# A change to a kernel

A Trainium2 kernel in Tile for eight cores. Each change is traced through the code before it is run; then its result is given, and at the end why.

## The inputs

From the reference program:

~~~python
D_MODEL = 2048
BATCH = 1
SEQ = 1024
DEPTH = 1
PE_DIM = 256
MIX_WIDTH = D_MODEL
ML_WIDTH = MIX_WIDTH // 2
ML_HEADS = 4
ML_DV = ML_WIDTH // ML_HEADS
ML_DQK = ML_DV // 2
ML_QK = ML_HEADS * ML_DQK
ML_CONV = 4
ML_CHUNK = 64
HG_WIDTH = MIX_WIDTH - ML_WIDTH
HG_EXPAND = 128
HG_HEADS = HG_WIDTH // HG_EXPAND
HG_DV = HG_WIDTH // HG_HEADS
HG_FDIM = HG_HEADS * HG_EXPAND
HG_CHUNK = 64
EPS = 1e-6
SPLIT_SIZES = (ML_QK, ML_QK, ML_WIDTH, ML_WIDTH, ML_WIDTH, ML_HEADS, ML_HEADS,
               HG_FDIM, HG_FDIM, HG_WIDTH, HG_WIDTH)
IN_COLS = sum(SPLIT_SIZES)
kernel_name = "hymba_mlstm_hgrn2_block"
_drawn_inputs = setup_float32
def setup_float32(seed: int = 0) -> dict:
    key = jax.random.key(0)
    ks = jax.random.split(key, 16)
    f32 = jnp.float32
    nrm = lambda k, shape, s: jax.random.normal(k, shape, f32) * s
    x = jax.random.normal(ks[0], (BATCH, SEQ, D_MODEL), f32)
    p = jax.random.normal(ks[1], (DEPTH, BATCH, SEQ, PE_DIM), f32)
    norm_w = 1.0 + nrm(ks[2], (DEPTH, D_MODEL), 0.05)
    w_in = nrm(ks[3], (DEPTH, D_MODEL, IN_COLS), D_MODEL ** -0.5)
    conv_w = nrm(ks[4], (DEPTH, ML_CONV, 2 * ML_QK), ML_CONV ** -0.5)
    conv_b = nrm(ks[5], (DEPTH, 2 * ML_QK), 0.02)
    ml_b_i = nrm(ks[6], (DEPTH, ML_HEADS), 0.1)
    ml_b_f = jnp.linspace(3.0, 6.0, ML_HEADS, dtype=f32)[None, :] + nrm(ks[7], (DEPTH, ML_HEADS), 0.1)
    ml_norm_w = 1.0 + nrm(ks[8], (DEPTH, ML_WIDTH), 0.05)
    hg_lb = nrm(ks[9], (DEPTH + 1, HG_FDIM), 0.1)
    hg_norm_w = 1.0 + nrm(ks[10], (DEPTH, HG_WIDTH), 0.05)
    w_out = nrm(ks[11], (DEPTH, MIX_WIDTH, D_MODEL), MIX_WIDTH ** -0.5)
    pe_norm_w = 1.0 + nrm(ks[12], (DEPTH, D_MODEL), 0.05)
    w_pg = nrm(ks[13], (DEPTH, D_MODEL, D_MODEL), D_MODEL ** -0.5)
    w_pe = nrm(ks[14], (DEPTH, PE_DIM, D_MODEL), PE_DIM ** -0.5)
    final_norm_w = 1.0 + nrm(ks[15], (D_MODEL,), 0.05)
    return {"x": x, "p": p, "norm_w": norm_w, "w_in": w_in, "conv_w": conv_w,
            "conv_b": conv_b, "ml_b_i": ml_b_i, "ml_b_f": ml_b_f, "ml_norm_w": ml_norm_w,
            "hg_lb": hg_lb, "hg_norm_w": hg_norm_w, "w_out": w_out, "pe_norm_w": pe_norm_w,
            "w_pg": w_pg, "w_pe": w_pe, "final_norm_w": final_norm_w}
def setup_float32(seed=0):
    import zlib
    import numpy as np
    out = dict(_drawn_inputs(seed))
    spreads = {}
    factors = {'conv_b': 8.0,
     'ml_b_i': 200.0,
     'ml_norm_w': 6.327,
     'hg_norm_w': 3.356,
     'pe_norm_w': 27.984}
    for name, (base, spread) in spreads.items():
        noise = np.random.default_rng([zlib.crc32(name.encode()), seed]).standard_normal(out[name].shape)
        drawn = base * np.exp(spread * noise) if base else spread * noise
        out[name] = __import__('jax').numpy.asarray(drawn.astype(out[name].dtype))
    for name, factor in factors.items():
        out[name] = (out[name] * factor).astype(out[name].dtype)
    return out
def setup_inputs():
    return {k: jnp.asarray(v).astype(jnp.bfloat16) for k, v in setup_float32(0).items()}
~~~

## The kernel

This version passes the check below. Lines that stand in the diff are not repeated here, as marked.

~~~python
import numpy as np
import ml_dtypes
import concourse.bass as bass
import concourse.tile as tile
from concourse import mybir
from concourse.libnrt import PhysicalAddress, get_dma_mask_from_physical, logical_to_physical_core_id
BF = mybir.dt.bfloat16
F32 = mybir.dt.float32
I32 = mybir.dt.int32
AF = mybir.ActivationFunctionType
OP = mybir.AluOpType
ALL = [list(range(8))]
EPS = 1e-6
# ... lines 14 to 19 stand in the diff
        "ml_b_i": (None, HEAD4),
        "ml_b_f": (None, HEAD4),
        "ml_norm_w": (None, CORE8),
        "hg_lb": (None, CORE8),
        "hg_norm_w": (None, CORE8),
    }
def _consts():
    t = np.arange(128)
    wm = np.zeros((128, NLV, 128), np.float32)
    mk = np.zeros((128, NLV, 128), np.float32)
    for l, h in enumerate(HALVES):
        for q in range(128):
            mid = (q // (2 * h)) * 2 * h + h
            if q < mid:
                wm[q + 1:mid, l, q] = 1.0
                mk[q, l, mid:mid + h] = 1.0
            else:
                wm[mid:q + 1, l, q] = 1.0
    wm[:, 7, :] = (t[:, None] <= t[None, :])
    mk[:, 7, :] = np.eye(128)
    us = (t[:, None] > t[None, :]).astype(np.float32)
    ident = np.eye(128, dtype=np.float32)
    bfc = np.concatenate([wm.reshape(128, -1), mk.reshape(128, -1), us, ident], axis=1)
    comb = ((t[:, None] % 64) == (t[None, :] % 64)).astype(np.float32)
    big = np.where(t[:, None] <= t[None, :], 0.0, 1e30).astype(np.float32)
    fc = np.concatenate([ident, comb, big], axis=1).astype(np.float32)
    return bfc.astype(ml_dtypes.bfloat16), fc
def kernel(tc, ins, outs):
    from contextlib import ExitStack
    with ExitStack() as es:
        _kernel(tc, ins, outs, es)
def _kernel(tc, ins, outs, es):
    nc = tc.nc
    V, S, T, P, G = nc.vector, nc.scalar, nc.tensor, nc.sync, nc.gpsimd
# ... lines 54 to 64 stand in the diff
        return wk.tile([128, n], dt, name=name, tag="wk")
    def f5(name):
# ... lines 67 to 84 stand in the diff
    IDB = cb[:, 2176:2304]
# ... lines 86 to 121 stand in the diff
    G.dma_start(out=vr[40:41, :], in_=ins["conv_b"][:, bass.ds(hd * 128, 128)])
# ... lines 123 to 137 stand in the diff
        it = sb.tile([128, n], I32, name=name + "_i", tag=name + "_i")
        y = sb.tile([128, n], F32, name=name + "_y", tag=name + "_y")
        t = sb.tile([128, n], F32, name=name + "_t", tag=name + "_t")
        V.tensor_scalar(out=it[:], in0=x.bitcast(I32), scalar1=1, scalar2=None, op0=OP.arith_shift_right)
        V.tensor_scalar(out=y[:].bitcast(I32), in0=it[:], scalar1=-1.0, scalar2=float(0x5F3759DF),
                        op0=OP.mult, op1=OP.add)
        for _ in range(3):
            V.tensor_tensor(out=t[:], in0=y[:], in1=y[:], op=OP.mult)
            V.tensor_tensor(out=t[:], in0=t[:], in1=x, op=OP.mult)
# ... lines 147 to 192 stand in the diff
    V.memset(qkp[:, :, 0:4], 0.0)
    Sf = cp.tile([128, 128], F32, name="Sf")
    Cf = cp.tile([128, 256], F32, name="Cf")
    mub = cp.tile([128, 6], F32, name="mub")
# ... lines 197 to 256 stand in the diff
        V.tensor_scalar(out=kt[:], in0=m1[:], scalar1=-1.0, scalar2=1.0, op0=OP.mult, op1=OP.add)
        tp = wkt(f"ktp{w}", BF, 512)
        for c in range(4):
# ... lines 260 to 273 stand in the diff
                ex = wkt(f"ex{w}{c}{hf}")
                T.matmul(ex[:], lf[:, cs], WM[:, 512 * hf:512 * hf + 512], start=True, stop=True)
# ... lines 276 to 281 stand in the diff
                s4 = src[:].rearrange("p (b s h) -> p b s h", s=2, h=h)[:, :, side, :]
                V.tensor_tensor(out=f4, in0=f4, in1=s4, op=OP.mult)
        V.tensor_tensor(out=F[:, 7, :], in0=F[:, 7, :], in1=d["hq"][:], op=OP.mult)
# ... lines 285 to 291 stand in the diff
                    l = 4 * hf + j
                    if l < 7:
# ... lines 294 to 304 stand in the diff
                su = wkt(f"su{w}{c}")
                T.matmul(su[:, 0:128], kd[:, cs], vh, start=True, stop=True)
                if first:
                    V.tensor_copy(Sf[:], su[:, 0:128])
                else:
                    V.scalar_tensor_tensor(out=Sf[:], in0=Sf[:], scalar=dec[:, c:c + 1], in1=su[:, 0:128],
                                           op0=OP.mult, op1=OP.add)
# ... lines 312 to 329 stand in the diff
        V.tensor_scalar(out=gc[:, 0:4], in0=gt[:, :, 0], scalar1=gb[:, 0:1], scalar2=None, op0=OP.add)
# ... lines 331 to 336 stand in the diff
        V.scalar_tensor_tensor(out=gc[:, 4:8], in0=fa[:], scalar=0.0, in1=ab[:], op0=OP.min, op1=OP.subtract)
        ip = wkt(f"ip{w}")
        lp = wkt(f"lp{w}")
        for c in range(4):
            T.matmul(lp[:, 128 * c:128 * c + 128], gc[:, 4 + c:5 + c].to_broadcast([128, 128]), IDF, start=True, stop=True)
        for c in range(4):
            T.matmul(ip[:, 128 * c:128 * c + 128], gc[:, c:c + 1].to_broadcast([128, 128]), IDF, start=True, stop=True)
        br = f5(f"br{w}")
        V.tensor_tensor_scan(out=br[:], data0=lp[:], data1=cb[:, 0:512], initial=(0.0 if w == 0 else mub[:, 5:6]),
                             op0=OP.add, op1=OP.bypass)
        ar = f5(f"ar{w}")
        V.tensor_tensor(out=ar[:], in0=ip[:], in1=br[:], op=OP.subtract)
        mu = f5(f"mu{w}")
        if w == 1:
            V.tensor_copy(mub[:, 0:1], mub[:, 4:5])
        V.tensor_tensor_scan(out=mu[:], data0=ar[:], data1=ar[:], initial=mub[:, 0:1], op0=OP.max, op1=OP.max)
# ... lines 353 to 359 stand in the diff
        ec = sb.tile([128, 8], F32, name=f"ec{w}", tag="ec")
# ... lines 361 to 390 stand in the diff
            T.matmul(sp[:, cs], d["k"][:, cs], d["q"][:, cs], start=True, stop=True)
        pm = b5(f"pm{w}")
        V.tensor_tensor(out=pm[:], in0=sp[:], in1=db[:], op=OP.mult)
        num = ac.tile([128, 512], F32, name=f"num{w}", tag="num")
        den = ac.tile([128, 512], F32, name=f"den{w}", tag="den")
        for c in range(4):
# ... lines 397 to 406 stand in the diff
                T.matmul(cu[:, 0:128], kw[:, cs], vx[:, w, c, 128:256], start=True, stop=True)
                T.matmul(cu[:, 128:256], kw[:, cs], ones_b[:], start=True, stop=True)
                if first:
                    V.tensor_copy(Cf[:], cu[:, 0:256])
                else:
                    V.scalar_tensor_tensor(out=Cf[:], in0=Cf[:], scalar=ec[:, 4 + c:5 + c], in1=cu[:, 0:256],
                                           op0=OP.mult, op1=OP.add)
# ... lines 414 to 419 stand in the diff
        S.activation(out=da[:], in_=den[:], func=AF.Abs)
        V.tensor_tensor(out=da[:], in0=da[:], in1=em[:], op=OP.max)
        V.scalar_tensor_tensor(out=da[:], in0=da[:], scalar=128.0 * EPS, in1=da[:], op0=OP.mult, op1=OP.mult)
        ss = wkt(f"nss{w}")
        T.matmul(ss[:], ones_b[:], n2[:], start=True, stop=True)
        msg = sb.tile([128, 8, 128], BF, name=f"msg{w}", tag="msg")
        V.tensor_tensor(out=msg[:, :, 64:128], in0=r3(ss[:]), in1=r3(da[:]), op=OP.add)
        S.activation(out=msg[:, :, 0:64], in_=r3(num[:]), func=AF.Copy, scale=vc[:, 42:43])
# ... lines 428 to 439 stand in the diff
    def gates_act(w):
        d = st[w]
        sgg = b5(f"sgg{w}")
        S.activation(out=sgg[:], in_=d["gg"][:], func=AF.Sigmoid)
        sgo = b5(f"sgo{w}")
        S.activation(out=sgo[:], in_=d["go"][:], func=AF.Sigmoid)
        sgz = b5(f"sgz{w}")
        S.activation(out=sgz[:], in_=d["gz"][:], func=AF.Sigmoid)
        V.tensor_tensor(out=sgg[:], in0=sgg[:], in1=d["gg"][:], op=OP.mult)
        V.tensor_tensor(out=sgz[:], in0=sgz[:], in1=d["gz"][:], op=OP.mult)
        V.tensor_tensor(out=sgz[:], in0=sgz[:], in1=sgo[:], op=OP.mult)
# ... lines 451 to 460 stand in the diff
        mr = d["mr"]
# ... lines 462 to 502 stand in the diff
        P.dma_start(out=wpe[:], in_=ins["w_pe"][0].rearrange("(k p) c -> p k c", p=128))
        pt = wkt("pt", BF, 1024)
        for w in range(2):
            for k in range(2):
                T.transpose(pt[:, (2 * w + k) * 64:(2 * w + k) * 64 + 64], pn[:, w, 128 * k:128 * k + 128], IDB[0:64, 0:64])
        pT = cp.tile([128, 2, 2, 64], BF, name="pT")
        V.tensor_copy(pT[:].rearrange("p a b c -> p (a b c)"), pt[:, 0:256])
        for w in range(2):
            esb[w] = cp.tile([128, 1024], BF, name=f"esb{w}")
            for b in range(2):
                ps = pjt(f"pe{w}{b}")
                for k in range(2):
                    for h in range(2):
                        T.matmul(ps[64 * h:64 * h + 64, :], pT[:, w, k, :], wpe[:, k, 1024 * h + 512 * b:1024 * h + 512 * b + 512],
# ... lines 517 to 553 stand in the diff
            t4 = tp[:].rearrange("p (j s t) -> p j s t", j=4, s=2)
# ... lines 555 to 579 stand in the diff
            for arm in tc.SwitchCoreId([mybir.EngineType.Pool, mybir.EngineType.SP], n=512):
                rank = arm.logical % 8
                chip = arm.logical - rank
                dst = logical_to_physical_core_id(chip, arm.node_id_4)
                pa = PhysicalAddress.from_phys(dst, node_id=arm.node_id_4)
                mask = get_dma_mask_from_physical(int(arm) % 128, dst)
                c_.remote_dma(ea[rank], ob, remote_sem=c_.sems[0], pid=pa.pnc, routing_id=pa.rid, dma_engine_mask=mask)
                if rank == 0:
                    tot = 0
                    for o in range(8):
                        src = logical_to_physical_core_id(chip + o, arm.node_id_4)
                        tot += bin(get_dma_mask_from_physical(src, dst)).count("1")
# ... lines 592 to 615 stand in the diff
~~~

## The check

Each version is built for the chip and then run in the instruction-level simulator with its race detector on. The run must end, and the outputs must be finite and agree with the reference within bounds. A version can fail by a data race, a semaphore race, a deadlock, NaN or inf, wrong values, a read of memory that it has not written, or a refusal by the build. The simulator fills memory that was never written with NaN and refuses most reads of bytes that still belong to an earlier tile. Tile gives a tile its slot at its first write; tiles of one tag take their slots in the order in which the code first writes them, while other ready work may be reordered; a deadlock over slots is found when the kernel is built. The race detector takes semaphore waits and drains, with what follows from them, as order. Queue order serves between TensorE's matmuls and transposes, except in the row-tile case below; on another engine it does not order a compute instruction's write after an earlier compute instruction's read, whatever the distance. It also counts as data races, when nothing orders them, two engines on one PSUM bank and 32-partition quadrant, reads included; two matmuls from different row tiles of one tiling mode into one bank and quadrant; and two Pool instructions in which different Q7 cores both read or both write the same 16 partitions, the cores being counted from each operand's start partition. A wait on an engine's compute instruction covers its earlier compute instructions. Most reads of SBUF or PSUM bytes last written under another tensor's name are refused, padding included.

## Change 1, to the kernel above

~~~diff
--- before.py
+++ after.py
@@ -14,6 +14,7 @@
 NLV = 8
 HALVES = [64, 32, 16, 8, 4, 2, 1]
 CORE8 = ("core_a", "core_b", "hbm")
+WPG_ORDER = [4, 5, 6, 0, 1, 2, 3, 7, 8, 9, 14, 15, 10, 11, 12, 13]
 HEAD4 = ("core_a", "core_b")
 def input_shard_spec():
     return {
@@ -54,11 +55,13 @@
     cp = es.enter_context(tc.sbuf_pool(name="cp", bufs=1))
     wp = es.enter_context(tc.sbuf_pool(name="wp", bufs=1))
     sb = es.enter_context(tc.sbuf_pool(name="sb", bufs=1))
-    fr = es.enter_context(tc.sbuf_pool(name="fr", bufs=5))
-    bp = es.enter_context(tc.sbuf_pool(name="bp", bufs=8))
+    d2 = es.enter_context(tc.sbuf_pool(name="d2", bufs=2))
+    fr = es.enter_context(tc.sbuf_pool(name="fr", bufs=4))
+    bp = es.enter_context(tc.sbuf_pool(name="bp", bufs=9))
     pj = es.enter_context(tc.psum_pool(name="pj", bufs=2))
     wk = es.enter_context(tc.psum_pool(name="wk", bufs=3))
     ac = es.enter_context(tc.psum_pool(name="ac", bufs=1))
+    es.enter_context(tc.manual_schedule(engines={mybir.EngineType.Activation}))
     def pjt(name):
         return pj.tile([128, 512], F32, name=name, tag="pj")
     def wkt(name, dt=F32, n=512):
@@ -67,18 +70,19 @@
         return fr.tile([128, 512], F32, name=name, tag="f")
     def b5(name):
         return bp.tile([128, 512], BF, name=name, tag="b")
+    def lnexp():
+        S.preload_act_table_set("natural_log_exp_and_others")
     xT = [wp.tile([128, 16, 512], BF, name=f"xT{w}", tag=f"xT{w}") for w in range(2)]
     def load_xT(w, q):
         P.dma_start_transpose(out=xT[w][:, 4 * q:4 * q + 4, :],
                               in_=ins["x"][0, 512 * w:512 * w + 512, 512 * q:512 * q + 512])
-    load_xT(0, 0)
-    load_xT(0, 1)
+    for q in range(4):
+        load_xT(0, q)
     bfc, fcn = _consts()
     cb = cp.tile([128, bfc.shape[1]], BF, name="cb")
     cf = cp.tile([128, fcn.shape[1]], F32, name="cf")
     cb_d = nc.inline_tensor(bfc, name="cbd")
     cf_d = nc.inline_tensor(fcn, name="cfd")
-    S.dma_start(out=cb[:, 2048:2304], in_=cb_d[:, 2048:2304])
     WM = cb[:, 0:1024]
     MK = cb[:, 1024:2048]
     US = cb[:, 2048:2176]
@@ -86,36 +90,38 @@
     IDF = cf[:, 0:128]
     COMB = cf[:, 128:256]
     BIG = cf[:, 256:384]
+    S.dma_start(out=cb[:, 2048:2304], in_=cb_d[:, 2048:2304])
     NR = 44
     vr = cp.tile([NR, 128], BF, name="vr")
     G.dma_start(out=vr[0:16, :], in_=ins["norm_w"][0].rearrange("(k p) -> k p", p=128))
+    pid_s = S.partition_id()
+    wi = ins["w_in"][0].rearrange("(k p) c -> p k c", p=128)
+    win = {n: wp.tile([128, 16, 136 if n == "v" else 128], BF, name="w_" + n, tag="w_" + n)
+           for n in ("f", "hq", "i", "q", "k", "v", "g", "o", "z")}
+    def ldw(eng, pid, n):
+        src = {"f": pid * 128 + 5128, "hq": pid * 128 + 4104, "i": pid * 128 + 6152, "g": pid * 128 + 7176,
+               "v": pid * 128 + 1024, "o": pid * 128 + 2048, "z": pid * 128 + 3072,
+               "q": (pid // 2) * 128, "k": (pid // 2) * 128 + 512}[n]
+        eng.dma_start(out=win[n][:, :, 0:128], in_=wi[:, :, bass.ds(src, 128)])
+    ldw(S, pid_s, "f")
     pid_p = P.partition_id()
     pid_g = G.partition_id()
     hd = pid_g // 2
-    winf = wp.tile([128, 18560], BF, name="win", tag="win")
-    win = winf[:].rearrange("p (k c) -> p k c", k=16)
-    wi = ins["w_in"][0].rearrange("(k p) c -> p k c", p=128)
-    r8 = pid_p * 128
-    h4 = (pid_p // 2) * 128
-    CF, CI, CV, CG, CQ, CK, CH, CGG, CO, CZ = 0, 128, 256, 384, 392, 520, 648, 776, 904, 1032
-    def ldw(dst, src):
-        P.dma_start(out=win[:, :, dst:dst + 128], in_=wi[:, :, bass.ds(src, 128)])
-    ldw(CQ, h4)
-    load_xT(0, 2)
-    load_xT(0, 3)
-    ldw(CK, h4 + 512)
-    ldw(CF, r8 + 5128)
-    ldw(CI, r8 + 6152)
-    ldw(CV, r8 + 1024)
-    P.dma_start(out=win[:, :, CG:CG + 8], in_=wi[:, :, 4096:4104])
     S.dma_start(out=cf[:], in_=cf_d[:])
-    S.dma_start(out=cb[:, 0:2048], in_=cb_d[:, 0:2048])
-    ldw(CH, r8 + 4104)
+    ldw(P, pid_p, "hq")
+    ldw(P, pid_p, "i")
+    P.dma_start(out=cb[:, 0:2048], in_=cb_d[:, 0:2048])
+    ldw(P, pid_p, "q")
+    ldw(P, pid_p, "k")
+    ldw(P, pid_p, "v")
+    P.dma_start(out=win["v"][:, :, 128:136], in_=wi[:, :, 4096:4104])
+    ldw(P, pid_p, "g")
     for q in range(4):
         load_xT(1, q)
-    ldw(CGG, r8 + 7176)
-    ldw(CO, r8 + 2048)
-    ldw(CZ, r8 + 3072)
+    ldw(P, pid_p, "o")
+    ldw(P, pid_p, "z")
+    lbr = cp.tile([128, 2, 128], BF, name="lbr")
+    G.dma_start(out=lbr[:], in_=ins["hg_lb"][:, :].partition_broadcast(128))
     G.dma_start(out=vr[16:32, :], in_=ins["pe_norm_w"][0].rearrange("(k p) -> k p", p=128))
     G.dma_start(out=vr[32:36, :], in_=ins["conv_w"][0, :, bass.ds(hd * 128, 128)])
     G.dma_start(out=vr[36:40, :], in_=ins["conv_w"][0, :, bass.ds(hd * 128 + 512, 128)])
@@ -123,15 +129,10 @@
     G.dma_start(out=vr[41:42, :], in_=ins["conv_b"][:, bass.ds(hd * 128 + 512, 128)])
     G.dma_start(out=vr[42:43, :], in_=ins["ml_norm_w"][:, :])
     G.dma_start(out=vr[43:44, :], in_=ins["hg_norm_w"][:, :])
-    lbr = cp.tile([128, 2, 128], BF, name="lbr")
-    G.dma_start(out=lbr[:], in_=ins["hg_lb"][:, :].partition_broadcast(128))
     gbb = cp.tile([128, 2], BF, name="gbb")
     G.dma_start(out=gbb[:, 0:1], in_=ins["ml_b_i"][0].partition_broadcast(128))
     G.dma_start(out=gbb[:, 1:2], in_=ins["ml_b_f"][0].partition_broadcast(128))
     pid_v = V.partition_id()
-    xo = cp.tile([128, 2, 1024], BF, name="xo")
-    ones_f = cp.tile([128, 128], F32, name="ones_f")
-    V.memset(ones_f[:], 1.0)
     ones_b = cp.tile([128, 128], BF, name="ones_b")
     V.memset(ones_b[:], 1.0)
     def rsqrt_dve(x, n, name):
@@ -147,46 +148,58 @@
             V.tensor_scalar(out=t[:], in0=t[:], scalar1=-0.5, scalar2=1.5, op0=OP.mult, op1=OP.add)
             V.tensor_tensor(out=y[:], in0=y[:], in1=t[:], op=OP.mult)
         return y
+    lb = cp.tile([128, 128], F32, name="lb")
+    oml = cp.tile([128, 128], F32, name="oml")
+    def jkt(name):
+        return sb.tile([128, 128], F32, name=name, tag="jk")
+    lbd = jkt("lbd")
+    V.tensor_tensor(out=lbd[:], in0=lbr[:, 0, :], in1=lbr[:, 1, :], op=OP.subtract)
     vc = cp.tile([128, NR], F32, name="vc")
     vtp = wkt("vtp", BF, 1024)
     T.transpose(vtp[:, 0:16], vr[0:16, :], IDB[0:16, 0:16])
     V.tensor_copy(vc[:, 0:16], vtp[:, 0:16])
-    RRt = cp.tile([128, 2, 512], F32, name="RRt")
     RC = cp.tile([128, 2, 4], F32, name="RC")
-    RR = [RRt[:, w, :].rearrange("p (r t) -> p r t", r=8) for w in range(2)]
-    sqp = sb.tile([128, 2, 4, 512], BF, name="sqp", tag="F")
-    def row_stats(w):
-        stp = wkt(f"stp{w}")
+    RRt = [None, None]
+    RR = [None, None]
+    sqp = sb.tile([128, 2, 4, 512], BF, name="sqp", tag="p2")
+    def r3(ap):
+        return ap.rearrange("p (r t) -> p r t", r=8)
+    stp = [None, None]
+    def row_squares(w):
+        if w == 0:
+            stp[0] = wkt("stp0")
         for q in range(4):
             t = sqp[:, (q if w == 0 else min(q, 1)) % 2, :, :]
             S.activation(out=t, in_=xT[w][:, 4 * q:4 * q + 4, :], func=AF.Square)
             if w == 0:
                 for j in range(4):
-                    T.matmul(stp[:], ones_b[:], t[:, j, :], start=(q == 0 and j == 0), stop=(q == 3 and j == 3))
+                    T.matmul(stp[0][:], ones_b[:], t[:, j, :], start=(q == 0 and j == 0), stop=(q == 3 and j == 3))
             elif q:
                 G.tensor_tensor(out=sqp[:, 0, :, :], in0=sqp[:, 0, :, :], in1=t, op=OP.add)
             for k in range(4 * q, 4 * q + 4):
                 V.tensor_scalar(out=xT[w][:, k, :], in0=xT[w][:, k, :], scalar1=vc[:, k:k + 1], scalar2=None, op0=OP.mult)
+    def row_rinv(w):
         if w == 1:
+            stp[1] = wkt("stp1")
             for j in range(4):
-                T.matmul(stp[:], ones_b[:], sqp[:, 0, j, :], start=(j == 0), stop=(j == 3))
-        rr = RRt[:, w, :]
-        V.tensor_scalar(out=rr, in0=stp[:], scalar1=1.0 / 2048, scalar2=EPS, op0=OP.mult, op1=OP.add)
+                T.matmul(stp[1][:], ones_b[:], sqp[:, 0, j, :], start=(j == 0), stop=(j == 3))
+        RRt[w] = sb.tile([128, 512], F32, name=f"RR{w}", tag="RR")
+        RR[w] = r3(RRt[w][:])
+        rr = RRt[w][:]
+        V.tensor_scalar(out=rr, in0=stp[w][:], scalar1=1.0 / 2048, scalar2=EPS, op0=OP.mult, op1=OP.add)
+        lnexp()
         S.activation(out=rr, in_=rr, func=AF.Ln)
         S.activation(out=rr, in_=rr, func=AF.Exp, scale=-0.5)
-        jk = sb.tile([128, 128], F32, name=f"rj{w}", tag="jk")
+        jk = jkt(f"rj{w}")
         for c in range(4):
             V.scalar_tensor_tensor(out=jk[:], in0=rr[:, 128 * c:128 * c + 128], scalar=1.0, in1=IDF,
                                    op0=OP.mult, op1=OP.mult, accum_out=RC[:, w, c:c + 1])
-    row_stats(0)
+    row_squares(0)
+    row_rinv(0)
     T.transpose(vtp[:, 512:512 + NR], vr[:], IDB[0:NR, 0:NR])
     V.tensor_copy(vc[:, 16:NR], vtp[:, 512 + 16:512 + NR])
     gb = cp.tile([128, 2], F32, name="gb")
     V.tensor_copy(gb[:], gbb[:])
-    lb = cp.tile([128, 128], F32, name="lb")
-    oml = cp.tile([128, 128], F32, name="oml")
-    lbd = cp.tile([128, 128], F32, name="lbd")
-    V.tensor_tensor(out=lbd[:], in0=lbr[:, 0, :], in1=lbr[:, 1, :], op=OP.subtract)
     S.activation(out=lb[:], in_=lbd[:], func=AF.Sigmoid)
     S.activation(out=oml[:], in_=lbd[:], func=AF.Sigmoid, scale=-1.0)
     qkp = cp.tile([128, 2, 516], BF, name="qkp")
@@ -197,60 +210,83 @@
     V.memset(mub[:], 0.0)
     vx = cp.tile([128, 2, 4, 256], BF, name="vx")
     st = [dict() for _ in range(2)]
-    def proj_col(w, col, name):
+    def t512(name, dt=F32, tag=None):
+        return sb.tile([128, 512], dt, name=name, tag=tag or name)
+    def proj_col(w, n, name):
         ps = pjt(name)
         for k in range(16):
-            T.matmul(ps[:], win[:, k, col:col + 128], xT[w][:, k, :], start=(k == 0), stop=(k == 15))
+            T.matmul(ps[:], win[n][:, k, 0:128], xT[w][:, k, :], start=(k == 0), stop=(k == 15))
         return ps
-    def r3(ap):
-        return ap.rearrange("p (r t) -> p r t", r=8)
-    def t512(name, dt=F32, w=None, tag=None, bufs=None):
-        return sb.tile([128, 512], dt, name=name, tag=tag or name)
-    def phase1a(w):
-        d = st[w]
-        d["cv"] = [None, None]
-        d["sq"] = [None, None]
-        for i, col in enumerate((CQ, CK)):
-            ps = proj_col(w, col, f"pqk{w}{i}")
+    def proj_tok(w, n, name):
+        ps = pjt(name)
+        for c in range(4):
+            for k in range(16):
+                T.matmul(ps[:, 128 * c:128 * c + 128], xT[w][:, k, 128 * c:128 * c + 128], win[n][:, k, :],
+                         start=(k == 0), stop=(k == 15))
+        return ps
+    def proj_hg(w):
+        d = st[w]
+        ps = proj_tok(w, "f", f"pf{w}")
+        d["sg"] = t512(f"sg{w}", tag="sg")
+        for c in range(4):
+            S.activation(out=d["sg"][:, 128 * c:128 * c + 128], in_=ps[:, 128 * c:128 * c + 128], func=AF.Copy,
+                         scale=RC[:, w, c:c + 1])
+        ps = proj_col(w, "hq", f"phq{w}")
+        d["hq"] = d2.tile([128, 512], BF, name=f"hq{w}", tag="hq")
+        V.tensor_tensor(out=r3(d["hq"][:]), in0=r3(ps[:]), in1=RR[w], op=OP.mult)
+        ps = proj_tok(w, "i", f"pi{w}")
+        V.tensor_tensor(out=vx[:, w, :, 0:128], in0=ps[:].rearrange("p (c e) -> p c e", c=4),
+                        in1=RC[:, w, :].unsqueeze(2).to_broadcast([128, 4, 128]), op=OP.mult)
+    def proj_ml(w):
+        d = st[w]
+        for i, n in enumerate(("q", "k")):
+            ps = proj_col(w, n, f"pqk{w}{i}")
             if w == 1:
                 V.tensor_copy(qkp[:, i, 1:4], qkp[:, i, 513:516])
             V.tensor_tensor(out=r3(qkp[:, i, 4:516]), in0=r3(ps[:]), in1=RR[w], op=OP.mult)
             a = f5(f"cv{w}{i}")
             V.tensor_scalar(out=a[:], in0=qkp[:, i, 4:516], scalar1=vc[:, 35 + 4 * i:36 + 4 * i],
                             scalar2=vc[:, 40 + i:41 + i], op0=OP.mult, op1=OP.add)
+            o = d2.tile([128, 512], BF, name=f"qk{w}{i}", tag=f"qk{i}")
             for j in range(3):
-                V.scalar_tensor_tensor(out=a[:], in0=qkp[:, i, 1 + j:513 + j], scalar=vc[:, 32 + 4 * i + j:33 + 4 * i + j],
-                                       in1=a[:], op0=OP.mult, op1=OP.add)
-            s_ = f5(f"sqk{w}{i}")
-            S.activation(out=s_[:], in_=a[:], func=AF.Sigmoid)
-            o = t512(f"qk{w}{i}", BF, tag=f"qk{i}")
+                V.scalar_tensor_tensor(out=(a[:] if j < 2 else o[:]), in0=qkp[:, i, 1 + j:513 + j],
+                                       scalar=vc[:, 32 + 4 * i + j:33 + 4 * i + j], in1=a[:], op0=OP.mult, op1=OP.add)
+            d["qk"[i]] = o
+        d["gt"] = sb.tile([128, 4, 2], F32, name=f"gt{w}", tag="gt")
+        for h in range(2):
+            ps = pjt(f"pv{w}{h}")
+            p3 = ps[:, 0:272].rearrange("p (c e) -> p c e", c=2)
+            for c in range(2):
+                for k in range(16):
+                    T.matmul(ps[:, 136 * c:136 * c + 136], xT[w][:, k, 256 * h + 128 * c:256 * h + 128 * c + 128],
+                             win["v"][:, k, :], start=(k == 0), stop=(k == 15))
+            rc = RC[:, w, 2 * h:2 * h + 2].unsqueeze(2)
+            V.tensor_tensor(out=vx[:, w, 2 * h:2 * h + 2, 128:256], in0=p3[:, :, 0:128],
+                            in1=rc.to_broadcast([128, 2, 128]), op=OP.mult)
+            pg = p3[:, :, 128:136].rearrange("p c (g h) -> p c g h", g=2)[:, :, :, bass.ds(pid_v // 2, 1)]
+            V.tensor_tensor(out=d["gt"][:, 2 * h:2 * h + 2, :], in0=pg.rearrange("p c g o -> p c (g o)"),
+                            in1=rc.to_broadcast([128, 2, 2]), op=OP.mult)
+    def qk_act(w):
+        d = st[w]
+        for i in range(2):
+            o = d["qk"[i]]
+            s_ = b5(f"sqk{w}{i}")
+            S.activation(out=s_[:], in_=o[:], func=AF.Sigmoid)
             if i == 0:
-                V.tensor_tensor(out=o[:], in0=a[:], in1=s_[:], op=OP.mult)
+                V.tensor_tensor(out=o[:], in0=o[:], in1=s_[:], op=OP.mult)
             else:
-                V.scalar_tensor_tensor(out=o[:], in0=a[:], scalar=128.0 ** -0.5, in1=s_[:], op0=OP.mult, op1=OP.mult)
-            d["qk"[i]] = o
-        d["sg"] = f5(f"sg{w}")
-        d["gt"] = sb.tile([128, 4, 2], F32, name=f"gt{w}", tag="gt")
-        for c in range(4):
-            ps = pjt(f"pB{w}{c}")
-            for k in range(16):
-                T.matmul(ps[:, 0:392], xT[w][:, k, 128 * c:128 * c + 128], win[:, k, 0:392],
-                         start=(k == 0), stop=(k == 15))
-            rc = RC[:, w, c:c + 1]
-            S.activation(out=d["sg"][:, 128 * c:128 * c + 128], in_=ps[:, 0:128], func=AF.Sigmoid, scale=rc)
-            V.tensor_scalar(out=vx[:, w, c, 0:256], in0=ps[:, 128:384], scalar1=rc, scalar2=None, op0=OP.mult)
-            V.tensor_scalar(out=d["gt"][:, c, :], in0=ps[:, 384:392].rearrange("p (g h) -> p g h", g=2)[:, :, bass.ds(pid_v // 2, 1)].rearrange("p g o -> p (g o)"), scalar1=rc, scalar2=None, op0=OP.mult)
-        ps = proj_col(w, CH, f"phq{w}")
-        d["hq"] = t512(f"hq{w}", BF, tag="hq")
-        V.tensor_tensor(out=r3(d["hq"][:]), in0=r3(ps[:]), in1=RR[w], op=OP.mult)
+                V.scalar_tensor_tensor(out=o[:], in0=o[:], scalar=128.0 ** -0.5, in1=s_[:], op0=OP.mult, op1=OP.mult)
     def bc4(ap):
         return ap.unsqueeze(1).to_broadcast([128, 4, 128])
-    def hg(w):
+    def f_act(w):
+        S.activation(out=st[w]["sg"][:], in_=st[w]["sg"][:], func=AF.Sigmoid)
+    def hgA(w):
         d = st[w]
         m1 = d["sg"]
         m13 = m1[:].rearrange("p (c e) -> p c e", c=4)
-        V.tensor_tensor(out=m13, in0=d["sg"][:].rearrange("p (c e) -> p c e", c=4), in1=bc4(oml[:]), op=OP.mult)
+        V.tensor_tensor(out=m13, in0=m13, in1=bc4(oml[:]), op=OP.mult)
         V.tensor_tensor(out=m13, in0=m13, in1=bc4(lb[:]), op=OP.add)
+        lnexp()
         lf = b5(f"lf{w}")
         S.activation(out=lf[:], in_=m1[:], func=AF.Ln)
         kt = b5(f"kt{w}")
@@ -260,14 +296,9 @@
             T.transpose(tp[:, 128 * c:128 * c + 128], kt[:, 128 * c:128 * c + 128], IDB)
         hk = b5(f"hk{w}")
         S.copy(out=hk[:], in_=tp[:])
-        tl = wkt(f"tl{w}")
-        T.matmul(tl[:], US, lf[:], start=True, stop=True)
-        te = b5(f"te{w}")
-        S.activation(out=te[:], in_=tl[:], func=AF.Exp)
-        kd = te
-        V.tensor_tensor(out=kd[:], in0=kt[:], in1=te[:], op=OP.mult)
         F = sb.tile([128, NLV, 512], BF, name=f"F{w}", tag="F")
         dec = sb.tile([128, 4], F32, name=f"dec{w}", tag="dec")
+        tl = wkt(f"tl{w}")
         for c in range(4):
             cs = slice(128 * c, 128 * c + 128)
             for hf in range(2):
@@ -276,6 +307,11 @@
                 S.activation(out=F[:, 4 * hf:4 * hf + 4, cs], in_=ex[:].rearrange("p (l t) -> p l t", l=4), func=AF.Exp)
                 if hf:
                     S.activation(out=dec[:, c:c + 1], in_=ex[:, 511:512], func=AF.Exp)
+            if c == 0:
+                T.matmul(tl[:], US, lf[:], start=True, stop=True)
+                kd = b5(f"te{w}")
+                S.activation(out=kd[:], in_=tl[:], func=AF.Exp)
+                V.tensor_tensor(out=kd[:], in0=kt[:], in1=kd[:], op=OP.mult)
         for l, h in enumerate(HALVES):
             for side, src in ((0, hk), (1, d["hq"])):
                 f4 = F[:, l, :].rearrange("p (b s h) -> p b s h", s=2, h=h)[:, :, side, :]
@@ -285,7 +321,8 @@
         ho = ac.tile([128, 512], F32, name=f"ho{w}", tag="ho")
         for c in range(4):
             cs = slice(128 * c, 128 * c + 128)
-            am = sb.tile([128, 1024], BF, name=f"am{w}{c}", tag="am")
+            first = (w == 0 and c == 0)
+            vh = vx[:, w, c, 0:128]
             for hf in range(2):
                 g = wkt(f"g{w}{c}{hf}")
                 for j in range(4):
@@ -294,11 +331,11 @@
                         T.matmul(g[:, 128 * j:128 * j + 128], F[:, l, cs], F[:, l, cs], start=True, stop=True)
                     else:
                         T.matmul(g[:, 128 * j:128 * j + 128], hk[:, cs], d["hq"][:, cs], start=True, stop=True)
-                V.tensor_tensor(out=am[:, 512 * hf:512 * hf + 512], in0=g[:], in1=MK[:, 512 * hf:512 * hf + 512], op=OP.mult)
-            first = (w == 0 and c == 0)
-            vh = vx[:, w, c, 0:128]
-            for l in range(8):
-                T.matmul(ho[:, cs], vh, am[:, 128 * l:128 * l + 128], start=(l == 0), stop=(first and l == 7))
+                am = b5(f"am{w}{c}{hf}")
+                V.tensor_tensor(out=am[:], in0=g[:], in1=MK[:, 512 * hf:512 * hf + 512], op=OP.mult)
+                for j in range(4):
+                    l = 4 * hf + j
+                    T.matmul(ho[:, cs], vh, am[:, 128 * j:128 * j + 128], start=(l == 0), stop=(first and l == 7))
             if not first:
                 T.matmul(ho[:, cs], st[0]["Sb"][:], F[:, 7, cs], start=False, stop=True)
             if not (w == 1 and c == 3):
@@ -312,18 +349,23 @@
                 sbt = sb.tile([128, 128], BF, name=f"Sb{w}{c}", tag="Sb")
                 V.tensor_copy(sbt[:], Sf[:])
                 st[0]["Sb"] = sbt
+        d["ho"] = ho
+    def hgB(w):
+        d = st[w]
+        ho = d["ho"]
         h2 = b5(f"hsq{w}")
         S.activation(out=h2[:], in_=ho[:], func=AF.Square)
         ss = wkt(f"hss{w}")
         T.matmul(ss[:], ones_b[:], h2[:], start=True, stop=True)
         rr = f5(f"hrr{w}")
         V.tensor_scalar(out=rr[:], in0=ss[:], scalar1=1.0 / 128, scalar2=EPS, op0=OP.mult, op1=OP.add)
+        lnexp()
         S.activation(out=rr[:], in_=rr[:], func=AF.Ln)
         S.activation(out=rr[:], in_=rr[:], func=AF.Exp, scale=-0.5)
         hn = t512(f"hn{w}", BF, tag="hn")
         V.tensor_tensor(out=hn[:], in0=ho[:], in1=rr[:], op=OP.mult)
         d["hn"] = hn
-    def ml(w):
+    def mlA(w):
         d = st[w]
         gt = d["gt"]
         gc = sb.tile([128, 8], F32, name=f"gc{w}", tag="gc")
@@ -331,6 +373,7 @@
         fa = sb.tile([128, 4], F32, name=f"fa{w}", tag="fa")
         V.tensor_scalar(out=fa[:], in0=gt[:, :, 1], scalar1=gb[:, 1:2], scalar2=None, op0=OP.add)
         ab = sb.tile([128, 4], F32, name=f"ab{w}", tag="ab")
+        lnexp()
         S.activation(out=ab[:], in_=fa[:], func=AF.Abs)
         S.activation(out=ab[:], in_=ab[:], func=AF.Exp, scale=-1.0)
         S.activation(out=ab[:], in_=ab[:], func=AF.Ln, bias=1.0)
@@ -353,7 +396,7 @@
         V.tensor_copy(mub[:, 1:5], mu[:, 127:512:128])
         V.tensor_copy(mub[:, 5:6], br[:, 511:512])
         acl = sb.tile([128, 4], F32, name=f"acl{w}", tag="acl")
-        jk = sb.tile([128, 128], F32, name=f"jk{w}", tag="jk")
+        jk = jkt(f"jk{w}")
         for c in range(4):
             V.scalar_tensor_tensor(out=jk[:], in0=ar[:, 128 * c:128 * c + 128], scalar=1.0, in1=IDF,
                                    op0=OP.mult, op1=OP.mult, accum_out=acl[:, c:c + 1])
@@ -361,30 +404,27 @@
         V.tensor_tensor(out=ec[:, 0:4], in0=acl[:], in1=mub[:, 1:5], op=OP.subtract)
         V.tensor_tensor(out=ec[:, 4:8], in0=mub[:, 0:4], in1=mub[:, 1:5], op=OP.subtract)
         S.activation(out=ec[:], in_=ec[:], func=AF.Exp)
-        dd = ar
+        kp = wkt(f"kp{w}", BF, 512)
+        for c in range(4):
+            T.transpose(kp[:, 128 * c:128 * c + 128], d["k"][:, 128 * c:128 * c + 128], IDB)
+        kw = b5(f"kw{w}")
         for c in range(4):
             cs = slice(128 * c, 128 * c + 128)
-            V.scalar_tensor_tensor(out=dd[:, cs], in0=mu[:, cs], scalar=acl[:, c:c + 1], in1=BIG,
+            S.activation(out=kw[:, cs], in_=kp[:, cs], func=AF.Copy, scale=ec[:, c:c + 1])
+        for c in range(4):
+            cs = slice(128 * c, 128 * c + 128)
+            V.scalar_tensor_tensor(out=ar[:, cs], in0=mu[:, cs], scalar=acl[:, c:c + 1], in1=BIG,
                                    op0=OP.subtract, op1=OP.max)
         db = b5(f"db{w}")
-        S.activation(out=db[:], in_=dd[:], func=AF.Exp, scale=-1.0)
-        wi_ = b5(f"wi{w}")
+        S.activation(out=db[:], in_=ar[:], func=AF.Exp, scale=-1.0)
+        qw = b5(f"wi{w}")
         for c in range(4):
             cs = slice(128 * c, 128 * c + 128)
-            S.activation(out=wi_[:, cs], in_=mu[:, cs], func=AF.Exp, scale=-1.0, bias=mub[:, c:c + 1])
-        qw = wi_
-        V.tensor_tensor(out=qw[:], in0=d["q"][:], in1=wi_[:], op=OP.mult)
+            S.activation(out=qw[:, cs], in_=mu[:, cs], func=AF.Exp, scale=-1.0, bias=mub[:, c:c + 1])
+        V.tensor_tensor(out=qw[:], in0=d["q"][:], in1=qw[:], op=OP.mult)
         V.tensor_tensor(out=br[:], in0=br[:], in1=mu[:], op=OP.add)
         V.tensor_scalar(out=br[:], in0=br[:], scalar1=-1.0, scalar2=24.0, op0=OP.mult, op1=OP.min)
-        em = br
-        S.activation(out=em[:], in_=br[:], func=AF.Exp)
-        kp = wkt(f"kp{w}", BF, 512)
-        for c in range(4):
-            T.transpose(kp[:, 128 * c:128 * c + 128], d["k"][:, 128 * c:128 * c + 128], IDB)
-        kw = b5(f"kw{w}")
-        for c in range(4):
-            cs = slice(128 * c, 128 * c + 128)
-            S.activation(out=kw[:, cs], in_=kp[:, cs], func=AF.Copy, scale=ec[:, c:c + 1])
+        S.activation(out=br[:], in_=br[:], func=AF.Exp)
         sp = wkt(f"sp{w}")
         for c in range(4):
             cs = slice(128 * c, 128 * c + 128)
@@ -397,10 +437,9 @@
             cs = slice(128 * c, 128 * c + 128)
             first = (w == 0 and c == 0)
             T.matmul(num[:, cs], vx[:, w, c, 128:256], pm[:, cs], start=True, stop=first)
+            T.matmul(den[:, cs], ones_b[:], pm[:, cs], start=True, stop=first)
             if not first:
                 T.matmul(num[:, cs], st[0]["Cb"][:, 0:128], qw[:, cs], start=False, stop=True)
-            T.matmul(den[:, cs], ones_b[:], pm[:, cs], start=True, stop=first)
-            if not first:
                 T.matmul(den[:, cs], st[0]["Cb"][:, 128:256], qw[:, cs], start=False, stop=True)
             if not (w == 1 and c == 3):
                 cu = wkt(f"cu{w}{c}")
@@ -414,6 +453,10 @@
                 cbt = sb.tile([128, 256], BF, name=f"Cb{w}{c}", tag="Cb")
                 V.tensor_copy(cbt[:], Cf[:])
                 st[0]["Cb"] = cbt
+        d["num"], d["den"], d["em"] = num, den, br
+    def mlB(w):
+        d = st[w]
+        num, den, em = d["num"], d["den"], d["em"]
         n2 = b5(f"n2{w}")
         S.activation(out=n2[:], in_=num[:], func=AF.Square)
         da = f5(f"da{w}")
@@ -428,12 +471,12 @@
         d["msg"] = msg
     def gates_mm(w):
         d = st[w]
-        for nm, col in (("g", CGG), ("o", CO), ("z", CZ)):
-            ps = proj_col(w, col, f"p{nm}{w}")
+        for nm in ("g", "o", "z"):
+            ps = proj_col(w, nm, f"p{nm}{w}")
             t = t512(f"g{nm}{w}", BF, tag=f"g{nm}")
             V.tensor_tensor(out=r3(t[:]), in0=r3(ps[:]), in1=RR[w], op=OP.mult)
             d["g" + nm] = t
-    def a2a(dst, src, tag):
+    def a2a(dst, src):
         with tc.collective(replica_groups=ALL, shared_outs=[dst], sems=1) as c_:
             c_.remote_dma_broadcast_einops(dst, src, remote_sem=c_.sems[0], rearrange="R p S f -> S p R f")
             c_.wait_inc(c_.sems[0], 16, acquire=[dst])
@@ -451,52 +494,53 @@
         yb = b5(f"yb{w}")
         V.scalar_tensor_tensor(out=yb[:], in0=d["hn"][:], scalar=vc[:, 43:44], in1=sgg[:], op0=OP.mult, op1=OP.mult)
         d["yh"] = sb.tile([128, 8, 64], BF, name=f"yh{w}", tag="yh")
-        a2a(d["yh"][:], r3(yb[:]), "h")
+        a2a(d["yh"][:], r3(yb[:]))
         V.tensor_tensor(out=d["msg"][:, :, 0:64], in0=d["msg"][:, :, 0:64], in1=r3(sgz[:]), op=OP.mult)
         mr = sb.tile([128, 8, 128], BF, name=f"mr{w}", tag="mr")
-        a2a(mr[:], d["msg"][:], "m")
+        a2a(mr[:], d["msg"][:])
         d["mr"] = mr
     def mlfix(w):
         d = st[w]
         mr = d["mr"]
         ssv = mr[:, :, 64:128].rearrange("p (h s) t -> p h s t", s=2)
-        s2 = fr.tile([128, 4, 64], F32, name=f"s2{w}", tag="f")
+        s2 = sb.tile([128, 4, 64], F32, name=f"s2{w}", tag="s2")
         V.tensor_tensor(out=s2[:], in0=ssv[:, :, 0, :], in1=ssv[:, :, 1, :], op=OP.add)
+        lnexp()
         S.activation(out=s2[:], in_=s2[:], func=AF.Ln, scale=1.0 / 256)
         S.activation(out=s2[:], in_=s2[:], func=AF.Exp, scale=-0.5)
-        ym = sb.tile([128, 4, 2, 64], BF, name=f"ym{w}", tag="ym")
         for s in range(2):
-            V.tensor_tensor(out=ym[:, :, s, :], in0=mr[:, :, 0:64].rearrange("p (h s) t -> p h s t", s=2)[:, :, s, :],
-                            in1=s2[:], op=OP.mult)
-        d["ym"] = ym
+            yv = mr[:, :, 0:64].rearrange("p (h s) t -> p h s t", s=2)[:, :, s, :]
+            V.tensor_tensor(out=yv, in0=yv, in1=s2[:], op=OP.mult)
     wout = wp.tile([128, 16, 2048], BF, name="wout")
     wo_d = ins["w_out"][0].rearrange("(k p) c -> p k c", p=128)
-    wpg = [None] * 4
     wg_d = ins["w_pg"][0].rearrange("(k p) c -> p k c", p=128)
-    def load_wpg(q, tag):
-        t = wp.tile([128, 4, 2048], BF, name=f"wpg{q}", tag=tag)
-        wpg[q] = t[:]
-        P.dma_start(out=wpg[q], in_=wg_d[:, 4 * q:4 * q + 4, :])
-    def load_last():
-        t = wp.tile([128, 9, 2048], BF, name="wpgL", tag="win")
-        for q in (2, 3):
-            wpg[q] = t[:, 4 * (q - 2):4 * (q - 2) + 4, :]
-            P.dma_start(out=wpg[q], in_=wg_d[:, 4 * q:4 * q + 4, :])
-        fwb[0] = t[:, 8, 0:1024]
-        for h in range(2):
-            P.dma_start(out=t[64 * h:64 * h + 64, 8, 0:1024], in_=ins["final_norm_w"][1024 * h:1024 * h + 1024].partition_broadcast(64))
-    def load_p2():
+    wpg = {}
+    pn = cp.tile([64, 2, 256], BF, name="pn")
+    fw = cp.tile([128, 1024], BF, name="fw")
+    def load_wout():
         for q in (2, 3, 0, 1):
             P.dma_start(out=wout[:, 4 * q:4 * q + 4, :], in_=wo_d[:, 4 * q:4 * q + 4, :])
-    pn = cp.tile([64, 2, 256], BF, name="pn")
-    fwb = [None]
-    def load_small2():
+        P.dma_start(out=pn[:], in_=ins["p"][0, 0].rearrange("(w r t) d -> t r w d", w=2, r=8)[:, bass.ds(pid_p, 1)]
+                    .rearrange("t o w d -> t (o w) d"))
+        for h in range(2):
+            P.dma_start(out=fw[64 * h:64 * h + 64, :], in_=ins["final_norm_w"][1024 * h:1024 * h + 1024].partition_broadcast(64))
+    def load_wpg4(k0, tag):
+        t = wp.tile([128, 4, 2048], BF, name=f"wpg{k0}", tag=tag)
+        for j in range(4):
+            wpg[k0 + j] = t[:, j, :]
+        P.dma_start(out=t[:], in_=wg_d[:, k0:k0 + 4, :])
+    def load_wpg(k, tag):
+        t = wp.tile([128, 2176 if tag == "w_v" else 2048], BF, name=f"wpg{k}", tag=tag)
+        wpg[k] = t[:, 0:2048]
+        P.dma_start(out=wpg[k], in_=wg_d[:, k, :])
+    xo = [None]
+    def load_xo():
+        t = wp.tile([128, 2, 1024], BF, name="xo", tag="w_z")
         xr = ins["x"][0].rearrange("(w r t) d -> t r w d", w=2, r=8)
         for h in range(2):
-            P.dma_start(out=xo[64 * h:64 * h + 64, :, :],
+            P.dma_start(out=t[64 * h:64 * h + 64, :, :],
                         in_=xr[:, bass.ds(pid_p, 1), :, 1024 * h:1024 * h + 1024].rearrange("t o w d -> t (o w) d"))
-        P.dma_start(out=pn[:], in_=ins["p"][0, 0].rearrange("(w r t) d -> t r w d", w=2, r=8)[:, bass.ds(pid_p, 1)]
-                    .rearrange("t o w d -> t (o w) d"))
+        xo[0] = t
     esb = [None, None]
     def e_stage():
         wpe = wp.tile([128, 2, 2048], BF, name="wpe", tag="xT0")
@@ -517,37 +561,32 @@
                                  start=(k == 0), stop=(k == 1))
                 S.copy(out=esb[w][:, 512 * b:512 * b + 512], in_=ps[:])
     def rowscale(acc, name):
+        n = acc.shape[1]
         pp = wkt(name + "_p")
-        T.matmul(pp[:, 0:acc.shape[1]], COMB, acc, start=True, stop=True)
+        T.matmul(pp[:, 0:n], COMB, acc, start=True, stop=True)
         ms = sb.tile([128, 1], F32, name=name + "_m", tag="rs_m")
-        n = acc.shape[1]
-        if n > 1:
-            tmp = sb.tile([128, 1], F32, name=name + "_s", tag="rs_s")
-            V.reduce_sum(tmp[:], pp[:, 0:n], axis=mybir.AxisListType.X)
-            V.tensor_scalar(out=ms[:], in0=tmp[:], scalar1=1.0 / 2048, scalar2=EPS, op0=OP.mult, op1=OP.add)
-        else:
-            V.tensor_scalar(out=ms[:], in0=pp[:, 0:1], scalar1=1.0 / 2048, scalar2=EPS, op0=OP.mult, op1=OP.add)
+        tmp = sb.tile([128, 1], F32, name=name + "_s", tag="rs_s")
+        V.reduce_sum(tmp[:], pp[:, 0:n], axis=mybir.AxisListType.X)
+        V.tensor_scalar(out=ms[:], in0=tmp[:], scalar1=1.0 / 2048, scalar2=EPS, op0=OP.mult, op1=OP.add)
         return rsqrt_dve(ms[:], 1, "rs")
-    every = [None, None]
-    def phase2(w):
+    def phase2a(w):
         d = st[w]
         hp = [pjt(f"hp{w}{b}") for b in range(2)]
         for kk in range(16):
             k = (kk + 8) % 16
-            lhs = d["yh"][:, k - 8, :] if k >= 8 else d["ym"][:].rearrange("p h s t -> p (h s) t")[:, k, :]
+            lhs = d["yh"][:, k - 8, :] if k >= 8 else d["mr"][:, k, 0:64]
             for b in range(2):
                 for h in range(2):
                     T.matmul(hp[b][64 * h:64 * h + 64, :], lhs, wout[:, k, 1024 * h + 512 * b:1024 * h + 512 * b + 512],
                              start=(kk == 0), stop=(kk == 15))
-        p2t = sb.tile([128, 4, 1024], BF, name=f"p2t{w}", tag="F")
-        hb, gs, ob = p2t[:, 0, :], p2t[:, 1, :], p2t[:, 3, :]
+        p2t = sb.tile([128, 4, 1024], BF, name=f"p2t{w}", tag="p2")
+        d["p2"] = p2t
+        hb = p2t[:, 0, :]
         hT = p2t[:, 2, :].rearrange("p (j s t) -> p j s t", j=8, s=2)
-        hss = sb.tile([128, 2], F32, name=f"hss_{w}", tag="hss_")
         pw = vc[:, 16:32].rearrange("p (s j) -> p j s", s=2)
         for b in range(2):
             bs = slice(512 * b, 512 * b + 512)
-            V.tensor_tensor(out=hb[:, bs], in0=hp[b][:], in1=xo[:, w, bs], op=OP.add)
-            S.activation(out=gs[:, bs], in_=hb[:, bs], func=AF.Square, accum_out=hss[:, b:b + 1])
+            V.tensor_tensor(out=hb[:, bs], in0=hp[b][:], in1=xo[0][:, w, bs], op=OP.add)
             tp = wkt(f"htp{w}{b}", BF, 512)
             for j in range(4):
                 T.transpose(tp[:, 128 * j:128 * j + 128], hb[:, 512 * b + 128 * j:512 * b + 128 * j + 128], IDB)
@@ -555,25 +594,39 @@
             for s in range(2):
                 V.tensor_tensor(out=hT[:, 4 * b:4 * b + 4, s, :], in0=t4[:, :, s, :],
                                 in1=pw[:, 4 * b:4 * b + 4, s].unsqueeze(2).to_broadcast([128, 4, 64]), op=OP.mult)
-        r1 = rowscale(hss[:], f"r1{w}")
+    def phase2s(w):
+        d = st[w]
+        hb, gs = d["p2"][:, 0, :], d["p2"][:, 1, :]
+        hss = sb.tile([128, 2], F32, name=f"hss_{w}", tag="hss_")
+        for b in range(2):
+            bs = slice(512 * b, 512 * b + 512)
+            S.activation(out=gs[:, bs], in_=hb[:, bs], func=AF.Square, accum_out=hss[:, b:b + 1])
+        d["r1"] = rowscale(hss[:], f"r1{w}")
+    def phase2b(w):
+        d = st[w]
+        p2t = d["p2"]
+        hb, gs, ob = p2t[:, 0, :], p2t[:, 1, :], p2t[:, 3, :]
+        jk = p2t[:, 2, :]
+        hT = p2t[:, 2, :].rearrange("p (j s t) -> p j s t", j=8, s=2)
+        r1 = d["r1"]
         gp = [pjt(f"gp{w}{b}") for b in range(2)]
-        order = [0, 1, 2, 3, 8, 9, 10, 11, 4, 5, 6, 7, 12, 13, 14, 15]
         for b in range(2):
-            for i, k in enumerate(order):
+            for i, k in enumerate(WPG_ORDER):
                 for h in range(2):
                     T.matmul(gp[b][64 * h:64 * h + 64, :], hT[:, k % 8, k // 8, :],
-                             wpg[k // 4][:, k % 4, 1024 * h + 512 * b:1024 * h + 512 * b + 512],
+                             wpg[k][:, 1024 * h + 512 * b:1024 * h + 512 * b + 512],
                              start=(i == 0), stop=(i == 15))
-        jk = p2t[:, 2, :]
         fss = sb.tile([128, 2], F32, name=f"fss{w}", tag="fss")
         for b in range(2):
             bs = slice(512 * b, 512 * b + 512)
             S.activation(out=gs[:, bs], in_=gp[b][:], func=AF.Sigmoid, scale=r1[:])
             V.tensor_tensor(out=gs[:, bs], in0=gs[:, bs], in1=esb[w][:, bs], op=OP.mult)
             V.tensor_tensor(out=hb[:, bs], in0=hb[:, bs], in1=gs[:, bs], op=OP.add)
-            S.activation(out=jk[:, bs], in_=hb[:, bs], func=AF.Square, accum_out=fss[:, b:b + 1])
+            S.activation(out=ob[:, bs], in_=hb[:, bs], func=AF.Square, accum_out=fss[:, b:b + 1])
         r2 = rowscale(fss[:], f"r2{w}")
-        V.scalar_tensor_tensor(out=ob, in0=hb, scalar=r2[:], in1=fwb[0], op0=OP.mult, op1=OP.mult)
+        V.scalar_tensor_tensor(out=ob, in0=hb, scalar=r2[:], in1=fw[:], op0=OP.mult, op1=OP.mult)
+    def out_stage(w):
+        ob = st[w]["p2"][:, 3, :]
         ea = nc.dram_tensor(f"ea{w}", [8, 128, 1024], BF)
         od = outs[0][0].rearrange("(w r t) d -> w r t d", w=2, r=8)
         with tc.collective(replica_groups=ALL, shared_outs=[ea[:]], sems=1, stream=f"out{w}") as c_:
@@ -592,24 +645,46 @@
                     c_.wait_inc(c_.sems[0], tot, acquire=[ea[:]])
                     for h in range(2):
                         P.dma_start(out=od[w, :, :, 1024 * h:1024 * h + 1024], in_=ea[:, 64 * h:64 * h + 64, :])
-    phase1a(0)
-    row_stats(1)
-    hg(0)
-    ml(0)
+    proj_hg(0)
+    f_act(0)
+    hgA(0)
+    proj_ml(0)
+    row_squares(1)
+    qk_act(0)
+    mlA(0)
     gates_mm(0)
-    load_p2()
-    load_small2()
-    phase1a(1)
+    row_rinv(1)
+    load_wout()
+    proj_hg(1)
+    hgB(0)
+    mlB(0)
     gates_act(0)
+    f_act(1)
+    hgA(1)
+    for k, tag in ((4, "w_f"), (5, "w_hq"), (6, "w_i")):
+        load_wpg(k, tag)
+    proj_ml(1)
     e_stage()
-    load_wpg(0, "xT0")
-    hg(1)
-    ml(1)
+    load_wpg4(0, "xT0")
+    for k, tag in ((7, "w_q"), (8, "w_k"), (9, "w_v")):
+        load_wpg(k, tag)
+    qk_act(1)
+    mlA(1)
     gates_mm(1)
-    load_wpg(1, "xT1")
-    load_last()
+    load_wpg(14, "w_g")
+    load_wpg(15, "w_o")
+    load_xo()
+    load_wpg4(10, "xT1")
     mlfix(0)
-    phase2(0)
+    phase2a(0)
+    hgB(1)
+    mlB(1)
     gates_act(1)
+    phase2s(0)
+    phase2b(0)
+    out_stage(0)
     mlfix(1)
-    phase2(1)
+    phase2a(1)
+    phase2s(1)
+    phase2b(1)
+    out_stage(1)
~~~

### Trace

1. The diff, in order.
 - `WPG_ORDER` is added.
 - Pools: new `d2` (2 bufs), `fr` 5→4, `bp` 8→9. `manual_schedule` covers Activation.
 - `lnexp()` preloads an activation table.
 - The single `win` becomes nine tags, `w_f` to `w_z`, and the loads are reordered.
 - `xo`, `ones_f` and `RRt` leave `cp`. `lbd` moves to tag `jk`, and `RR` and `p2` become `sb` tags.
 - `row_stats` splits into `row_squares` and `row_rinv`; `phase1a` into `proj_hg` and `proj_ml`; `hg`, `ml` and `phase2` into parts.
 - `am` moves to tag `b`. `mlfix` works in place in `mr`, and `s2` gets its own tag.
 - `wpg` is loaded per k into freed weight tags, `xo` goes into `w_z`, and `fw` into `cp`.
 - The driver sequence is reordered.

2. `jk` has one slot. `lbd = jkt("lbd")` is written first, `rj0` is first written in `row_rinv(0)`, and `lbd` is read only afterwards by the two Sigmoids. Can this lock? Activation's fixed order there is Ln, Exp, Sigmoid, Sigmoid. None of these reads `rj0` or `RC`: Ln and Exp work on `rr`, and the Sigmoids read `lbd`, whose producer is an earlier Vector subtract. Vector is not in the manual set. The Sigmoids therefore run, `lbd` is released, and `rj0` gets the slot.

3. One-slot tags with two windows.
 - `RR0` is read last in `gates_mm(0)`; `row_rinv(1)` follows it.
 - `p2` holds `sqp` until the matmuls in `row_rinv(1)`, then `p2t0` until `out_stage(0)`, then `p2t1`.
 - `mr0` and `yh0` are last read in `phase2a(0)`; `gates_act(1)` follows.
 - `msg0`, `hn0` and `gg/go/gz` end in `gates_act(0)`, before `gates_mm(1)`, `hgB(1)` and `mlB(1)`.
 - `ho0` ends in `hgB(0)` and `num0`/`den0` in `mlB(0)`, before `hgA(1)` and `mlA(1)`.
 - No successor needs a slot whose tenant is read later in a way that depends on that successor.

4. Rotating tags. For `f` with four slots, the first writes run cv00, cv01, br0, ar0, mu0, hrr0, da0. `br0` stays alive as `em` until `mlB(0)`; the others end within their functions, so a slot is always reachable. For `b` with nine, `lf, kt, hk, te` plus the `am` halves rotate: the first `am` halves fill the remaining five slots, and the sixth takes the slot of `lf` or `kt`, both already consumed. `mlA` holds kw, db, wi and pm. `wk` with three: `tl` is named before the loop but first written after ex00 and ex01, in code order, and each of these is consumed by an Exp that stands in that order.

5. PSUM. `pj` 2 + `wk` 3 + `ho`, `num`, `den` is eight banks. In `num`, trip c=0 starts and stops; for c=1, `start=True` clears the bank's bits, the `Cb` matmul then adds to columns just set, and earlier columns are complete. `den` is another bank, so interleaving the two groups clears nothing of the other's. The Trainium skill (PSUM) gives the zero region as one bank times the written quadrants, so `hp` halves at partitions 0 and 64 stay apart. `proj_tok` finishes each 128-column group before starting the next, and `pv` does the same with 136 columns.

6. Weight indices. `WPG_ORDER` holds each of 0 to 15 once. Loads give 4, 5, 6 in `w_f, w_hq, w_i`; 0–3 in `xT0`; 7, 8, 9 in `w_q, w_k, w_v`; 14, 15 in `w_g, w_o`; 10–13 in `xT1`. All are written under their names before `phase2b(0)`. Each tag's last old reader precedes its load: `w_f` ends in `proj_hg(1)`, `w_q` in `proj_ml(1)`, `xT0` in `gates_mm(0)` and then `wpe` in `e_stage`.

7. Values. The last convolution tap writes `o` from `a`, and the Sigmoid and product then use `o`. `sg` is scaled by Copy, then squashed in place by `f_act`. In `mlfix`, `yv` is scaled in place and `phase2a` reads `mr[:, k, 0:64]`, the same head-major order as the old `ym`. These agree.

8. Space, in bytes per partition, small tiles padded to 32.
 - `cp`: cb 4608, cf 1536, vr 256, lbr 512, gbb 32, ones_b 256, lb and oml 1024, vc 192, RC 32, gb 32, qkp 2080, Sf 512, Cf 1024, mub 32, vx 4096, pn 1024, fw 2048, pT 512, esb 4096: 23904.
 - `wp`: xT 2×16384, weights 8×4096+4352, wout 65536: 135424.
 - `sb`: p2 8192, RR 2048, jk 512, rsqrt and row-scale scalars 224, sg 2048, gt 32, F 8192, dec 32, Sb 256, hn 1024, gc/fa/ab/acl/ec 160, Cb 512, msg 2048, gates 3072, yh 1024, mr 2048, s2 1024: 32448.
 - `d2`: 3 tags × 2 × 1024 = 6144. `fr`: 4×2048 = 8192. `bp`: 9×1024 = 9216.
 - The sum is 215328.

9. Does that fit? The Trainium skill (SBUF) gives 224 KiB active and about 208 KiB usable after the descriptor scratch, which is 212992. The total is 2336 over. The old version as a check: `cp` 31072, `wp` 135424, `sb` 25280, `fr` 10240, `bp` 8192, together 210208, which is about 2,600 under and agrees with its passing. The difference item by item: `cp` −7168 (xo 4096, RRt 4096, ones_f 512 and lbd 512 out, fw 2048 in); `sb` +7168 (p2 8192, RR 2048, sg 2048 and s2 1024 in; am 2048, qk/hq 3072 and ym 1024 out); `d2` +6144; `fr` −2048; `bp` +1024. That is +5120, which matches. All pools are entered on one stack and live together, so nothing overlaps.

10. Weighing. Slot order, accumulation, indices and values close. The one thing that does not close is the space total, which exceeds the stated usable size by about 2.3 KiB. It would be met at the build, before any run. The stated limit is approximate, which leaves real doubt. If the limit is larger, the riskiest access is `rj0` taking `lbd`'s slot, closed by the Sigmoids that do not depend on it. The forecast is a refusal for space.

Verdict before the run: the build refuses it (chance of passing: 42 in 100).

### Result

The version was refused by the build.

~~~text
ValueError: Not enough space for pool "bp" with 9 kb per partition, max_allocated=0 in MemoryType.SB. There was 6.5625 kb per partition left
Pool allocated at kernel.py:71
~~~

## Why change 1 failed

Another version passed the same check. Against the failing version:

~~~diff
--- before.py
+++ after.py
@@ -40,10 +40,10 @@
     mk[:, 7, :] = np.eye(128)
     us = (t[:, None] > t[None, :]).astype(np.float32)
     ident = np.eye(128, dtype=np.float32)
-    bfc = np.concatenate([wm.reshape(128, -1), mk.reshape(128, -1), us, ident], axis=1)
+    big = np.where(t[:, None] <= t[None, :], 0.0, 1e30).astype(np.float32)
+    bfc = np.concatenate([wm.reshape(128, -1), mk.reshape(128, -1), us, ident, big], axis=1)
     comb = ((t[:, None] % 64) == (t[None, :] % 64)).astype(np.float32)
-    big = np.where(t[:, None] <= t[None, :], 0.0, 1e30).astype(np.float32)
-    fc = np.concatenate([ident, comb, big], axis=1).astype(np.float32)
+    fc = np.concatenate([ident, comb], axis=1).astype(np.float32)
     return bfc.astype(ml_dtypes.bfloat16), fc
 def kernel(tc, ins, outs):
     from contextlib import ExitStack
@@ -89,8 +89,8 @@
     IDB = cb[:, 2176:2304]
     IDF = cf[:, 0:128]
     COMB = cf[:, 128:256]
-    BIG = cf[:, 256:384]
-    S.dma_start(out=cb[:, 2048:2304], in_=cb_d[:, 2048:2304])
+    BIG = cb[:, 2304:2432]
+    S.dma_start(out=cb[:, 2048:2432], in_=cb_d[:, 2048:2432])
     NR = 44
     vr = cp.tile([NR, 128], BF, name="vr")
     G.dma_start(out=vr[0:16, :], in_=ins["norm_w"][0].rearrange("(k p) -> k p", p=128))
@@ -120,7 +120,7 @@
         load_xT(1, q)
     ldw(P, pid_p, "o")
     ldw(P, pid_p, "z")
-    lbr = cp.tile([128, 2, 128], BF, name="lbr")
+    lbr = fr.tile([128, 2, 128], BF, name="lbr", tag="f")
     G.dma_start(out=lbr[:], in_=ins["hg_lb"][:, :].partition_broadcast(128))
     G.dma_start(out=vr[16:32, :], in_=ins["pe_norm_w"][0].rearrange("(k p) -> k p", p=128))
     G.dma_start(out=vr[32:36, :], in_=ins["conv_w"][0, :, bass.ds(hd * 128, 128)])
@@ -151,8 +151,8 @@
     lb = cp.tile([128, 128], F32, name="lb")
     oml = cp.tile([128, 128], F32, name="oml")
     def jkt(name):
-        return sb.tile([128, 128], F32, name=name, tag="jk")
-    lbd = jkt("lbd")
+        return sb.tile([128, 128], BF, name=name, tag="jk")
+    lbd = fr.tile([128, 128], F32, name="lbd", tag="f")
     V.tensor_tensor(out=lbd[:], in0=lbr[:, 0, :], in1=lbr[:, 1, :], op=OP.subtract)
     vc = cp.tile([128, NR], F32, name="vc")
     vtp = wkt("vtp", BF, 1024)
@@ -503,7 +503,7 @@
         d = st[w]
         mr = d["mr"]
         ssv = mr[:, :, 64:128].rearrange("p (h s) t -> p h s t", s=2)
-        s2 = sb.tile([128, 4, 64], F32, name=f"s2{w}", tag="s2")
+        s2 = fr.tile([128, 4, 64], F32, name=f"s2{w}", tag="f")
         V.tensor_tensor(out=s2[:], in0=ssv[:, :, 0, :], in1=ssv[:, :, 1, :], op=OP.add)
         lnexp()
         S.activation(out=s2[:], in_=s2[:], func=AF.Ln, scale=1.0 / 256)
@@ -549,7 +549,7 @@
         for w in range(2):
             for k in range(2):
                 T.transpose(pt[:, (2 * w + k) * 64:(2 * w + k) * 64 + 64], pn[:, w, 128 * k:128 * k + 128], IDB[0:64, 0:64])
-        pT = cp.tile([128, 2, 2, 64], BF, name="pT")
+        pT = bp.tile([128, 2, 2, 64], BF, name="pT", tag="b")
         V.tensor_copy(pT[:].rearrange("p a b c -> p (a b c)"), pt[:, 0:256])
         for w in range(2):
             esb[w] = cp.tile([128, 1024], BF, name=f"esb{w}")
~~~

The rule comes from the message: all SBUF pools open at once must fit together in SBUF. The SBUF page gives about 208 KiB usable per partition, or 212992 bytes.

`bp` asks for `bufs=9` slots of `[128, 512]` BF, 9 × 1024 = 9216 bytes. The message leaves 6.5625 KiB, 6720 bytes, so 2496 are missing. The change adds 5120 to a kernel that had about 2,600 spare on the printed tiles: `d2` +6144, `bp` +1024, `sb` +7168, against `cp` −7168 and `fr` −2048. The large `sb` additions are the separate `p2` tag (8192), `RR`, `sg` and `s2`. Printed tiles sum to 2336 over; the other 160 bytes are not identified by printed code.

The repair takes back:
- `BIG` moved from `cf` to BF in `cb`: 256 net
- `lbr` to tag `f`: 512
- `jkt` to BF: 256
- `s2` to tag `f`: 1024
- `pT` to tag `b`: 512

That is 2560, 64 more than needed. Moving `lbd` to `f` saves nothing itself but lets `jk` shrink to BF. The fault is cured, since the bytes are really gone. In the kernel before the change, `bp` with 8 and no `d2` kept the sum inside, although `fr` with 5 took 2048 more.

On a chip. The build refuses this version, so no program exists and nothing reaches a chip.

The trace in hindsight. The forecast was right, and by the real cause. Steps 8 and 9 decided it, adding the pools to 215328 bytes.

Step 9 is false in a number: "The total is 2336 over." The message gives 9216 − 6720 = 2496, so 160 more. The printed tiles do recount to 215328. Every line of the kernel stands in the listing or in the diff, so no tile is left out of that count, and where the rest goes is not shown. The pool sums, the old total 210208 and the difference +5120 recount correctly.

The result settles the doubt over the approximate limit: the builder enforces one within 160 bytes of it. The slot, PSUM and index findings of steps 2 to 7 were not run in this version. No second fault was named.

To carry over. When a change adds pools, tags or buffers to a kernel whose SBUF is nearly full, add up every pool open at once in bytes, checking the method against the version that passed. A total past about 208 KiB per partition is then a likely build refusal even when the excess is only 2 KiB.
